# A change to a kernel

A Trainium2 kernel in raw Bass. Each change is traced through the code before it is run; then its result is given, and at the end why.

## The inputs

From the reference program:

~~~python
D_MODEL = 1024
BATCH = 1
SEQ = 512
DEPTH = 1
DEC_BATCH = 8
DEC_SEQ = 4
PAST_LEN = 4096
PAGE_SIZE = 128
ML_HEADS = 4
ML_DK = 128
ML_DV = 128
GLA_HEADS = 4
GLA_DK = 64
GLA_DV = 128
GLA_RANK = 16
GLA_TAU = 16.0
MIX_WIDTH = ML_HEADS * ML_DV + GLA_HEADS * GLA_DV
CHUNK = 64
N_MEM = 256
XA_HEADS = 4
XA_DH = D_MODEL // XA_HEADS
D_FF = 2816
EPS = 1e-6
IN_SIZES = (ML_HEADS * ML_DK, ML_HEADS * ML_DK, ML_HEADS * ML_DV, ML_HEADS, ML_HEADS, ML_HEADS * ML_DV,
            GLA_HEADS * GLA_DK, GLA_HEADS * GLA_DK, GLA_HEADS * GLA_DV, GLA_RANK, GLA_HEADS * GLA_DV)
D_IN = sum(IN_SIZES)
kernel_name = 'hymba_mlstm_gla_macaron_memxattn_step'
~~~

The reference program's inputs, by name, type and shape:

~~~text
x_prompt: float32 [1, 512, 1024]
x_sample: float32 [8, 4, 1024]
mem_prompt: float32 [1, 256, 1024]
cache_mem_k: float32 [1, 8, 256, 4, 256]
cache_mem_v: float32 [1, 8, 256, 4, 256]
state_mlstm_c: float32 [1, 8, 4, 128, 128]
state_mlstm_n: float32 [1, 8, 4, 128]
state_mlstm_m: float32 [1, 8, 4]
state_gla_s: float32 [1, 8, 4, 64, 128]
ffn1_norm_g: float32 [1, 1024]
ffn1_w_gate: float32 [1, 1024, 2816]
ffn1_w_up: float32 [1, 1024, 2816]
ffn1_w_down: float32 [1, 2816, 1024]
mix_norm_g: float32 [1, 1024]
w_in: float32 [1, 1024, 3608]
mlstm_b_i: float32 [1, 4]
mlstm_b_f: float32 [1, 4]
mlstm_out_g: float32 [1, 512]
gla_w_a2: float32 [1, 16, 256]
gla_b_a: float32 [1, 256]
gla_out_g: float32 [1, 512]
w_out: float32 [1, 1024, 1024]
xattn_norm_g: float32 [1, 1024]
mem_norm_g: float32 [1, 1024]
xattn_w_q: float32 [1, 1024, 1024]
xattn_w_k: float32 [1, 1024, 1024]
xattn_w_v: float32 [1, 1024, 1024]
xattn_w_o: float32 [1, 1024, 1024]
ffn2_norm_g: float32 [1, 1024]
ffn2_w_gate: float32 [1, 1024, 2816]
ffn2_w_up: float32 [1, 1024, 2816]
ffn2_w_down: float32 [1, 2816, 1024]
final_norm_g: float32 [1024]
~~~

## The kernel

This version passes the check below. Parts that the changes do not touch are left out, as marked.

~~~python
import concourse.bass as bass
from concourse import mybir
from contextlib import ExitStack
D = 1024
ND = D // 128
TP, B, TS = 512, 8, 4
NS = B * TS
T = TP + NS
HT = T // 2
FF = 2816
NF = FF // 128
H, DK, DV, GK = 4, 128, 128, 64
# ... lines 13 to 20 left out
COL_MQ, COL_MI, COL_MF, COL_MO, COL_GQ, COL_GA, COL_GG = 0, 1536, 1540, 1544, 2056, 3080, 3096
# ... lines 22 to 29 left out
HALF = UNIT // 2
F32, F32R = mybir.dt.float32, mybir.dt.float32r
ALU, ACT, AX = mybir.AluOpType, mybir.ActivationFunctionType, mybir.AxisListType
def build(nc, a, o):
    ctx = ExitStack()
    with ctx:
        sems = {}
        def sem(name):
            if name not in sems:
                sems[name] = ctx.enter_context(nc.semaphore(name))
            return sems[name]
# ... lines 41 to 56 left out
        AT_SLOTS = AT_W - 4 * 4 * HALF
        AT_RING = AT_SLOTS + 10 * 4 * HALF
        slots, p = at("slots", [128, 10, HALF], AT_SLOTS)
# ... lines 60 to 99 left out
        cols, p = at("cols", [128, NC, 3, H], p)
# ... lines 101 to 275 left out
        P1, P2, P3, P4, P5, P6, P7, W11, W12, W21, W22 = range(11)
        N_PLAIN = 4
        COMBO = {P1: 0, P2: 2, P3: 1, P4: 6, P5: 3, P6: 5, P7: 4}
        SLOT = {P1: 0, P6: 0, P3: 1, P2: 1, P4: 2, P7: 3, P5: 4, W11: 0, W12: 1, W22: 2, W21: 3}
        CHUNKS = ((0, 4), (8, 3), (14, 4))
        JOBS = []
        for n in range(2):
            for c, (k0, nq) in enumerate(CHUNKS):
                for t in range(nq):
                    if t or not c:
                        JOBS.append(("gate", n, c, t))
                    JOBS.append(("up", n, c, t))
                if c + 1 < len(CHUNKS):
                    JOBS.append(("gate", n, c + 1, 0))
                JOBS += [("down", n, c, m) for m in range(4)]
                if c + 1 < len(CHUNKS):
                    pass
        N_JOB = len(JOBS) // 2
        SEQ, GROUPS = [], []
        for n in range(2):
            base_ = len(SEQ)
            for J in range(N_JOB * n, N_JOB * n + N_PLAIN):
                SEQ += [(J, W11), (J, W21), (J, W12), (J, W22)]
            pairs = [(k, k + 1) for k in range(base_, base_ + 4 * N_PLAIN, 2)]
            for J in range(N_JOB * n + N_PLAIN, N_JOB * (n + 1)):
                k = len(SEQ)
                if J == N_JOB * n + N_PLAIN:
                    SEQ += [(J, P1)]
                elif JOBS[J][0] == "down" and JOBS[J - 1][0] == "up":
                    SEQ += [(J - 1, P3), (J, P1)]
                else:
                    SEQ += [(J, P1), (J - 1, P3)]
                pairs += [(k,)] if J == N_JOB * n + N_PLAIN else [(k, k + 1)]
                k = len(SEQ)
                SEQ += [(J, P6), (J, P5), (J, P7), (J, P2), (J, P4)]
                pairs += [(k, k + 1), (k + 2, k + 3), (k + 4,)]
            pairs += [(len(SEQ),)]
            SEQ += [(N_JOB * (n + 1) - 1, P3)]
            GROUPS += pairs
        N_PROD = len(SEQ) // 2
        AT = {jp: i for i, jp in enumerate(SEQ)}
        assert N_JOB % 2 == 0 and N_PROD == 7 * N_JOB - 3 * N_PLAIN
        RING_AT = (0, 0)
        CHAIN = [k for k in range(len(SEQ)) if SEQ[k][1] in (P1, P6, P7)]
        CHAIN_NO = {SEQ[k]: q for q, k in enumerate(CHAIN)}
        def plain(J):
            return J % N_JOB < N_PLAIN
        def nth(J):
            return J // N_JOB * (N_JOB - N_PLAIN) + J % N_JOB - N_PLAIN + 1
        N_NTH = N_JOB - N_PLAIN
        TILE_NO, SILU_NO, q = {}, {}, 0
        for J in range(2 * N_JOB):
            for m in range(2):
                if plain(J) and (JOBS[J][0], m) != ("up", 1):
                    TILE_NO[J, m] = len(TILE_NO) + 1
            if JOBS[J][0] == "gate":
                SILU_NO[J] = (q + 1, q + (1 if plain(J) else 2))
                q = SILU_NO[J][1]
        def gate_of_quad(J):
            return max(j for j in range(J + 1) if JOBS[j][0] == "gate" and JOBS[j][1:] == JOBS[J][1:])
        def half_size(J):
            return 128 * (CHUNKS[JOBS[J][2]][1] if JOBS[J][0] == "down" else 4)
        GROUPS = [g for pair_ in GROUPS for g in
                  ([pair_] if len({half_size(SEQ[k][0]) for k in pair_}) == 1 else [(k,) for k in pair_])]
        GROUP_OF = {k: g for g in range(len(GROUPS)) for k in GROUPS[g]}
        G_FIRST = [GROUP_OF[N_PROD * n] for n in range(2)] + [len(GROUPS)]
        def quad_of(J):
            return NF // 2 * JOBS[J][1] + CHUNKS[JOBS[J][2]][0] // 2 + JOBS[J][3]
        SUM_NO = {}
        for k in range(len(SEQ)):
            if SEQ[k][1] in (P1, P2):
                SUM_NO[SEQ[k][0], P6 if SEQ[k][1] == P1 else P3] = len(SUM_NO) + 1
# ... lines 348 to 353 left out
        def two(a_, b_):
            stop = b_ + 1 if b_ > a_ else b_ - 1
            return slice(a_, stop if stop >= 0 else None, b_ - a_)
        def sources(g):
            q = [slot_of(*SEQ[k]) for k in GROUPS[g]]
            hs = half_size(SEQ[GROUPS[g][0]][0])
            if len(q) == 1:
                return slots[:, q[0], 0:hs]
            return slots[:, two(q[0], q[1]), 0:hs]
        def ring_part(g, part):
            q = [ring_slot(k) for k in GROUPS[g]]
            hs = half_size(SEQ[GROUPS[g][0]][0])
# ... lines 366 to 370 left out
        def y_bank(J):
            return x_bank(J) + (2 if JOBS[J][0] == "down" else 1)
        def z_bank(J):
            return x_bank(J) + (1 if JOBS[J][0] == "down" else 2)
        def bank_of(J, p_):
            return x_bank(J) if p_ in (P1, P6, P7, P4) else y_bank(J) if p_ in (P5, P3) else z_bank(J)
        def part_of(J, p_):
            if p_ == P7:
                return part3[:, :]
            return parts[:, J % 2, (1 if p_ == P1 else 0) if JOBS[J][0] != "down" else (0 if p_ == P1 else 1), :]
        def adders_to(J):
            return sum(JOBS[j][0] != "gate" and not plain(j) for j in range(J + 1))
        def all_adders():
            return adders_to(2 * N_JOB - 1)
# ... lines 385 to 391 left out
        gate = [by_row(a["ffn1_w_gate"]), by_row(a["ffn2_w_gate"])]
        up = [by_row(a["ffn1_w_up"]), by_row(a["ffn2_w_up"])]
        down = [by_row(a["ffn1_w_down"]), by_row(a["ffn2_w_down"])]
        def last_up(n):
            return max(J for J in range(N_JOB * n, N_JOB * (n + 1)) if JOBS[J][0] == "up")
        LAST_UP = CHUNKS[-1][1] - 1
        mem_k_out = o["mem_k"][0, 0].rearrange("(mb p) h d -> p mb (h d)", p=128)
        mem_v_out = o["mem_v"][0, 0].rearrange("(mb p) h d -> p mb (h d)", p=128)
        block = ctx.enter_context(nc.Block())
        @block.sync
        def _(sp):
            raw_ready = [sem(f"raw_ready{n}") for n in range(4)]
            lo_done = sem("lo_done")
            sp.dma_start(const[:, 0:C_LEVEL], a["consts"][:, 0:C_LEVEL]).then_inc(sem("const_in"), 16)
            for c in range(NC):
                sp.dma_start(xp_nat[:, c, :], a["x_prompt"][0, c * L:(c + 1) * L, :]).then_inc(sem(f"x_in{c}"), 16)
            def load(slot, src, free):
                if free is not None:
                    sp.wait_ge(lo_done, free)
                kts, cols = src.shape[1], src.shape[2]
                dst = raw[slot][:, 0:kts * cols].rearrange("p (k c) -> p k c", k=kts)
                sp.dma_start(dst, src).then_inc(raw_ready[slot], 16)
            def load_job(J):
                kind, n, c, t = JOBS[J]
                k0, nq = CHUNKS[c]
                b_, nk = 5 * (J % 2), half_size(J) // 128
                if kind == "down":
                    src = [down[n][:, k0:k0 + 2 * nq, 128 * (2 * t + m):128 * (2 * t + m) + 128] for m in range(2)]
                else:
                    src = [(gate if kind == "gate" else up)[n][:, :, 128 * (k0 + t + nq * m):128 * (k0 + t + nq * m) + 128]
                           for m in range(2)]
                def block(q):
                    return slots[:, b_ + q, 0:128 * nk].rearrange("p (k c) -> p k c", c=128)
                if n and J % N_JOB < 2:
                    sp.wait_ge(lo_done, N_UNIT)
                if plain(J):
                    for q, (m, h), name in ((0, (0, 0), "main"), (3, (1, 0), "main"), (1, (0, 1), "job"), (2, (1, 1), "job")):
                        if J % N_JOB >= 2:
                            sp.wait_ge(sem("prod_lo"), below(J - 2, {0: W11, 3: W21, 1: W12, 2: W22}[q]))
                        sp.dma_start(block(q), src[m][:, h * nk:(h + 1) * nk, :]).then_inc(sem(f"{name}_in{J % 2}"), 16)
                    return
                if plain(J - 2):
                    sp.wait_ge(sem("prod_lo"), below(J - 2, W21))
                else:
                    sp.wait_ge(sem("prod_lo"), max(below(J - 2, P5), below(J - 2, P7)))
                for q in (3, 4):
                    sp.dma_start(block(q), src[1][:, 0:nk, :]).then_inc(sem(f"left_in{J % 2}"), 16)
                if plain(J - 2):
# ... lines 440 to 450 stand in the diff
            def load_blocks(w, u0, bodies, col, step=512):
                with sp.Fori(0, bodies) as i:
                    for k in range(4):
                        load((u0 + k) % 4, w[:, :, bass.ds(i * step + (col + 128 * k), 128)], i * 4 + (u0 + k - 3))
            def load_first(u, src):
                J = N_JOB - 1
                if u == 0:
                    sp.wait_ge(sem("prod_lo"), max(below(J, P5), below(J, P7)))
                if u == 1:
                    sp.wait_ge(sem("prod_lo"), below(J, P6))
                    sp.wait_ge(sem("slot_sums"), SUM_NO[J, P3])
                if u == 2:
                    sp.wait_ge(sem("prod_lo"), max(below(J, P3), below(J, P4)))
                if u == 3:
                    sp.wait_ge(sem("prod_mm"), N_PROD)
                if src is not None:
                    load(u, src, None)
            for J in range(N_JOB):
# ... lines 469 to 472 left out
            sp.dma_start(gate_unit[:, :, :], w_in[:, :, COL_MI:COL_MI + 128]).then_inc(sem("gate_i_in"), 16)
            sp.wait_ge(sem("gate_i_in"), 16)
            sp.dma_start(gate_unit[:, :, 32:32 + H], w_in[:, :, COL_MF:COL_MF + H])\
              .then_inc(raw_ready[(U_IN + 1) % 4], 16)
            for k in range(8):
                src = w_in[:, :, COL_GQ + 128 * k:COL_GQ + 128 * k + 128]
                if k < 2:
                    load_first(Z_GQ + k, src)
                else:
                    load((Z_GQ + k) % 4, src, Z_GQ + k - 3)
# ... lines 483 to 491 left out
            for J in range(N_JOB, 2 * N_JOB):
                load_job(J)
            for c in range(NC):
                sp.wait_ge(sem("y_act"), c + 1)
                sp.wait_ge(sem("y_dve"), c + 1)
                sp.dma_start(o["y_prompt"][0, c * L:(c + 1) * L, :], yf_tok[:, c, :]).then_inc(sem("y_out"), 16)
            sp.wait_ge(sem("y_act"), NC + 1)
            sp.wait_ge(sem("y_dve"), NC + 1)
            sp.dma_start(o["y_sample"].rearrange("b t d -> (b t) d"), yf_s[:, :]).then_inc(sem("y_out"), 16)
            sp.wait_ge(sem("y_out"), 16 * (NC + 1))
        @block.gpsimd
        def _(pool):
            steps = [0]
            def link(ins):
                steps[0] += 1
                ins.then_inc(sem("pool_chain"), 1)
                pool.wait_ge(sem("pool_chain"), steps[0])
            pool.wait_ge(sem("x_in3"), 16)
            pool.dma_start(const[:, C_LEVEL:], a["consts"][:, C_LEVEL:]).then_inc(sem("small_in"), 16)
            pool.dma_start(sel[:, :, :], a["sel"].rearrange("h (k p) -> h k p", k=H)).then_inc(sem("small_in"), 16)
            pool.dma_start(a2w[:, :], a["gla_w_a2"][0]).then_inc(sem("small_in"), 16)
            pool.dma_start(gate_b[0:H, :], a["mlstm_b_i"].rearrange("a h -> h a")).then_inc(sem("small_in"), 16)
# ... lines 514 to 534 stand in the diff
            pool.wait_ge(sem("norm_inv"), 2)
            pool.memset(lv_acc[:, :, :, :], 0.0).then_inc(sem("zeros_set"), 1)
            c_in = a["state_mlstm_c"][0].rearrange("b h k v -> h k b v")
            s_in = a["state_gla_s"][0].rearrange("b (p r) k v -> p (r k) b v", r=2)
            c_out = o["mlstm_c_s"][0].rearrange("b h k v -> h k b v")
            s_out = o["gla_s_s"][0].rearrange("b (p r) k v -> p (r k) b v", r=2)
            pool.wait_ge(sem("pe_unit"), U_IN + NZ)
            pool.wait_ge(sem("rows_made"), 1)
            for h in range(H):
                pool.dma_start(ring[:, h, :, :], c_in[h]).then_inc(sem("state_in"), 16)
            pool.wait_ge(sem("levels_done"), 1)
            pool.dma_start(s_nrow[:, :], a["state_mlstm_n"][0].rearrange("b h k -> (b h) k"))\
                .then_inc(sem("n_in"), 16)
            for pr in range(2):
                pool.dma_start(gla_ring[:, pr, :, :], s_in[pr]).then_inc(sem("gla_in"), 16)
            pool.memset(s_st[64:128, 0:H:2, :], 0.0).then_inc(sem("zeros_set"), 1)
# ... lines 551 to 589 left out
            def load_cache(src, b, buf):
                pool.dma_start(kv[buf][:, :, :], src[0, b].rearrange("(mb p) h d -> p mb (h d)", p=128))\
# ... lines 592 to 601 left out
            pool.wait_ge(sem("mem_kT_mm"), 2)
            pool.wait_ge(sem("k_stored"), 16)
            load_cache(a["cache_mem_k"], 3, K_BUF[3])
            for b in range(4, B):
                pool.wait_ge(sem("kT_mm"), 4 * (b - 3))
                load_cache(a["cache_mem_k"], b, K_BUF[b])
            pool.wait_ge(sem("kT_mm"), 4 * 5)
            load_cache(a["cache_mem_v"], 0, V_BUF[0])
            pool.wait_ge(sem("sc_mm"), NC)
            pool.wait_ge(sem("q_padded"), 1)
            for b in range(1, 4):
                load_cache(a["cache_mem_v"], b, V_BUF[b])
            for b in range(4, 7):
                pool.wait_ge(sem("kT_mm"), 4 * (b + 2))
                load_cache(a["cache_mem_v"], b, V_BUF[b])
# ... lines 617 to 624 stand in the diff
            pe_unit, evac = sem("pe_unit"), sem("evac")
            steps = [0]
            def link(ins):
                steps[0] += 1
                ins.then_inc(sem("act_chain"), 1)
                act.wait_ge(sem("act_chain"), steps[0])
            def split(u0, i=0, per=0):
                act.wait_ge(raw_ready[u0 % 4], 16 * (u0 // 4 + 1) + i * (4 * per))
                if u0 < 2:
                    act.wait_ge(sem("prod_mm"), 1 + max(k for k in range(N_PROD) if ring_slot(k) in ((1, 2), (3, 4))[u0]))
                else:
                    act.wait_ge(pe_unit, i * per + (u0 - 1))
                act.activation(w_hi[u0 % 2][:, :], raw[u0 % 4][:, :], ACT.Copy).then_inc(sem("hi_done"), 1)
            def square(r, src, ready, value, i=0, per=0):
                act.wait_ge(ready, value)
                if r >= 2:
                    act.wait_ge(sem("acc_done"), i * per + (r - 1))
                act.activation(sq[r % 2][:, :], src, ACT.Square).then_inc(sem("sq_done"), 1)
# ... lines 643 to 653 left out
                   .then_inc(sem("xnh_done"), 1)
            act.dma_start(xs_nat[:, :], a["x_sample"].rearrange("b t d -> (b t) d")).then_inc(sem("xs_in"), 16)
            rows_of = [("ffn1_norm_g", G_FFN1, 8), ("mix_norm_g", G_MIX, 8), ("xattn_norm_g", G_XA, 8),
                       ("ffn2_norm_g", G_FFN2, 8), ("final_norm_g", G_FIN, 8),
                       ("mem_norm_g", G_MEM, 8), ("mlstm_out_g", G_ML, 4), ("gla_out_g", G_GLA, 4), ("gla_b_a", G_BA, 2)]
            for name, g, n in rows_of:
                src = a[name] if name == "final_norm_g" else a[name][0]
                act.dma_start(gain_rows[g:g + n, :], src.rearrange("(n p) -> n p", p=128))\
                    .then_inc(sem("gains_in"), 16)
            act.preload_act_table_set(LOG_EXP)
            def x_square(c):
                n = L if c < NC else NS
                src = xp_nat[:, c, :] if c < NC else xs_nat[:, :]
                link(act.activation(x_junk[0:n, :], src, ACT.Square, accum_out=x_ss[0:n, c:c + 1]))
            def split_hi(g):
# ... lines 669 to 681 stand in the diff
                    act.wait_ge(sem("prod_mm"), last_ - 4)
                elif last_ >= N_PROD:
                    act.wait_ge(pe_unit, N_UNIT - (1 if last_ - N_PROD < 2 else 0))
                act.activation(ring_part(g, 0), sources(g), ACT.Copy).then_inc(sem("prod_hi"), 1)
            def xs_hi_of(n, j, part):
                lo, hi = ((0, 3), (3, 7))[part]
                act.wait_ge(sem("xf_made"), 16 * n + 4 * j + (1, 4)[part])
                act.activation(xs_hi[:, lo:hi, j, :], xf8[:, lo + 1:hi + 1, :], ACT.Copy).then_inc(sem("xs_hi_done"), 1)
            def plain_silu(J):
                act.wait_ge(sem("tile_read"), TILE_NO[J, 1])
                act.activation(gt[:, :, :], gt[:, :, :], ACT.Silu).then_inc(sem("silu_done"), 1)
            def product_done(k):
                J, p_ = SEQ[k]
                kind, n, c, t = JOBS[J]
                if p_ in (P1, P6, P7):
                    act.wait_ge(sem("prod_mm"), k + 1)
                    if nth(J) > 2 and p_ != P7:
                        act.wait_ge(sem("fs_read"), nth(J) - 2)
                    if nth(J) > 1 and p_ == P7:
                        act.wait_ge(sem("c22_read"), nth(J) - 1)
                    act.activation(part_of(J, p_), ps[:, x_bank(J), 0:HT], ACT.Copy, scale=-1.0 if p_ == P7 else 1.0)\
                       .then_inc(sem("part_made"), 1)
                if p_ == P4 and kind == "gate":
# ... lines 705 to 708 left out
            def gate_rest(J):
                act.wait_ge(sem("fs_read"), nth(J))
# ... lines 711 to 719 left out
            def tile_done(J, m):
                n, d = JOBS[J][1], 2 * JOBS[J][3] + m
                if n == 0:
                    norm_hi(G_MIX, d, sem("fs_read"), nth(J))
                    square(d, x[:, d, :], sem("fs_read"), nth(J))
                else:
                    square(24 + d, x[:, d, :], sem("fs_read"), nth(J))
            def kind_at(k, p_, kind):
                return 0 <= k < 2 * N_PROD and SEQ[k][1] == p_ and JOBS[SEQ[k][0]][0] == kind
            def ffn(n):
                first, end, after = N_PROD * n, N_PROD * (n + 1), N_PROD * n + 4 * N_PLAIN
                act.preload_act_table(ACT.Silu)
                for k in range(first, end + 4):
                    J = SEQ[k][0] if k < after else None
                    if first <= k < end and k >= after:
                        product_done(k)
                    if kind_at(k, P3, "up") and SEQ[k][0] == last_up(n):
                        h_hi(SEQ[k][0], 0)
                        h_hi(SEQ[k][0], 1)
                    if k + 5 < end:
# ... lines 740 to 742 left out
                    if k < after:
                        if (k - first) % 4 == 3 and JOBS[J][0] == "gate":
# ... lines 745 to 748 left out
                    if k - first in (8, 16):
                        h_hi(N_JOB * n + (k - first) // 4 - 1, 0)
                        h_hi(N_JOB * n + (k - first) // 4 - 1, 1)
                    if n == 0 and k == end - 1:
                        split(U_IN)
                    if after <= k - 5 < end and kind_at(k - 5, P3, "gate"):
                        gate_rest(SEQ[k - 5][0])
                    if after <= k - 3 < end and kind_at(k - 3, P3, "up") and SEQ[k - 3][0] != last_up(n):
                        h_hi(SEQ[k - 3][0], 0)
                    if after <= k - 5 < end and kind_at(k - 5, P3, "up") and SEQ[k - 5][0] != last_up(n):
                        h_hi(SEQ[k - 5][0], 1)
                    for m in range(2):
                        if first <= k - 1 - 2 * m < end - 1 and kind_at(k - 1 - 2 * m, P3, "down")\
# ... lines 762 to 784 left out
            J = N_JOB - 1
# ... lines 786 to 821 left out
            def kv_evac(n):
                act.wait_ge(pe_unit, U_KV + 4 * n + 4)
                dst, q = (mem_k_nat, mem_v_nat)[n // 2], 2 * (B_KV[n] % 4)
                cols = slice(512 * (n % 2), 512 * (n % 2) + 512)
                act.activation(dst[:, 0, cols], ps[:, q, :], ACT.Copy, scale=mem_r[:, 0, 0:1])
                act.activation(dst[:, 1, cols], ps[:, q + 1, :], ACT.Copy, scale=mem_r[:, 0, 1:2]).then_inc(evac, 1)
# ... lines 828 to 844 left out
            for k in range(NZ):
# ... lines 846 to 867 left out
                if k == S_ROWS:
                    act.wait_ge(sem("rows_made"), 1)
                    for dst, src, scale in ((R_WI, R_WI, 1.0), (R_EM, R_M, -1.0), (R_WL, R_WL, 1.0)):
                        act.activation(rows[:, dst, :], rows[:, src, :], ACT.Exp, scale=scale)\
# ... lines 872 to 880 left out
            def key_tokens(c):
# ... lines 882 to 884 left out
                for h in range(H):
                    ins = act.activation(kw_tok[:, h, :], ps[:, 4, h * DK:(h + 1) * DK], ACT.Copy,
                                         scale=cols[:, c, 1, h:h + 1])
# ... lines 888 to 1046 left out
        @block.vector
        def _(dve):
# ... lines 1049 to 1058 left out
            def add_square(r):
# ... lines 1060 to 1063 left out
                else:
                    dve.wait_ge(sem("acc_done"), r)
                    dve.tensor_tensor(acc[:, :], acc[:, :], sq[r % 2][:, :], ALU.add).then_inc(sem("acc_done"), 1)
# ... lines 1067 to 1072 left out
            link(dve.memset(acc[:, TP:T], 0.0))
            for c in range(NC):
                if c == 3:
                    dve.wait_ge(sem("gain_mm"), 1)
                    dve.tensor_copy(gains[:, :], ps[:, 0, 256:256 + N_GAIN])
                    dve.tensor_copy(x[:, :, TP:T], ps[:, 0, 0:ND * NS].rearrange("p (d t) -> p d t", d=ND))\
                       .then_inc(sem("xs_made"), 1)
                dve.wait_ge(sem("xT_mm"), c + 1)
                dve.tensor_copy(x[:, 4:8, c * L:(c + 1) * L], ps[:, 2 * c + 1, :].rearrange("p (d t) -> p d t", d=4))\
                   .then_inc(sem("x_dve"), 1)
            def split_lo(g):
                dve.wait_ge(sem("prod_hi"), g + 1)
                dve.tensor_tensor(ring_part(g, 1), sources(g), ring_part(g, 0).bitcast(F32), ALU.subtract)\
                   .then_inc(sem("prod_lo"), 1)
                for k in GROUPS[g]:
                    J, p_ = SEQ[k]
# ... lines 1089 to 1095 stand in the diff
                        dve.wait_ge(sem("prod_lo"), g + 1)
# ... lines 1097 to 1102 stand in the diff
                dve.wait_ge(sem("xs_hi_done"), 8 * n + 2 * j + part + 1)
                dve.tensor_tensor(xs_lo[:, lo:hi, j, :], xf8[:, lo + 1:hi + 1, :], xs_hi[:, lo:hi, j, :].bitcast(F32),
                                  ALU.subtract).then_inc(sem("xs_lo_done"), 1)
            def negative_sum(buf, out, a_, b_):
                return dve.scalar_tensor_tensor(out=buf[:, out], in0=buf[:, a_], scalar=-1.0, in1=buf[:, b_],
                                                op0=ALU.mult, op1=ALU.subtract)
            def xf_of(n, gain, j):
                if j or n:
                    dve.wait_ge(sem("xs_lo_done"), 8 * n + 2 * j)
                dve.scalar_tensor_tensor(out=xf8[:, 1::-1, :], in0=halves(x[:, j, :]),
                                         scalar=gains[:, gain + j:gain + j + 1], in1=rhalf, op0=ALU.mult, op1=ALU.mult)
                dve.scalar_tensor_tensor(out=xf8[:, 3:1:-1, :], in0=halves(x[:, j + 4, :]),
                                         scalar=gains[:, gain + j + 4:gain + j + 5], in1=rhalf, op0=ALU.mult, op1=ALU.mult)\
                   .then_inc(sem("xf_made"), 1)
            def xf_sums(n, j):
                dve.wait_ge(sem("xf_made"), 16 * n + 4 * j + 1)
# ... lines 1119 to 1126 left out
            def plain_out(J, m):
                b_ = x_bank(J) + 2 * m
                dve.wait_ge(sem("prod_mm"), AT[J, (W12, W22)[m]] + 1)
                if JOBS[J][0] == "gate":
                    dve.tensor_tensor(two_of(gt, m), ps[:, b_:b_ + 2, 0:HT], rhalf, ALU.mult).then_inc(sem("tile_read"), 1)
                else:
                    dve.tensor_tensor(two_of(hf8, m), ps[:, b_:b_ + 2, 0:HT], two_of(gt, m), ALU.mult)\
# ... lines 1134 to 1138 left out
            def evac_left(J):
                dve.wait_ge(sem("part_made"), CHAIN_NO[J, P6] + 1)
                xt = x_pair(JOBS[J][3])[:, 0:2, :]
                link(dve.scalar_tensor_tensor(out=xt, in0=parts[:, J % 2, :, :], scalar=0.5, in1=xt,
                                              op0=ALU.mult, op1=ALU.add))
            def evac_c22(J):
                kind = JOBS[J][0]
                Y = ps[:, y_bank(J), 0:HT]
                dve.wait_ge(sem("part_made"), CHAIN_NO[J, P7] + 1)
                dve.wait_ge(sem("prod_mm"), AT[J, P5] + 1)
                if kind == "down":
                    xt = x_pair(JOBS[J][3])[:, 3, :]
                    link(dve.tensor_tensor(part3[:, :], part3[:, :], Y, ALU.subtract))
                    ins = dve.scalar_tensor_tensor(out=xt, in0=part3[:, :], scalar=0.5, in1=xt, op0=ALU.mult, op1=ALU.add)
                else:
                    ins = dve.tensor_tensor((gt if kind == "gate" else hf8)[:, 2, :], part3[:, :], Y, ALU.subtract)
                ins.then_inc(sem("c22_read"), 1)
            def evac_x(J, k):
                kind, X = JOBS[J][0], ps[:, x_bank(J), 0:HT]
                if kind == "gate":
                    return
                dve.wait_ge(sem("prod_mm"), k + 1)
                if kind == "down":
                    xt = x_pair(JOBS[J][3])[:, 2, :]
                    dve.scalar_tensor_tensor(out=xt, in0=X, scalar=-0.5, in1=xt, op0=ALU.mult, op1=ALU.add)\
# ... lines 1164 to 1168 left out
            def evac_fs(J, k):
                kind, q = JOBS[J][0], x_bank(J) + 1
                FS = ps[:, q:q + 2, 0:HT]
                dve.wait_ge(sem("prod_mm"), k + 1)
                if kind == "down":
                    xt = x_pair(JOBS[J][3])[:, 0:2, :]
                    dve.scalar_tensor_tensor(out=xt, in0=FS, scalar=0.5, in1=xt, op0=ALU.mult, op1=ALU.add)\
                       .then_inc(sem("fs_read"), 1)
                else:
                    dve.wait_ge(sem("part_made"), CHAIN_NO[J, P6] + 1)
                    dve.tensor_tensor((gt if kind == "gate" else hf8)[:, 0:2, :], FS, parts[:, J % 2, :, :], ALU.add)\
                       .then_inc(sem("fs_read"), 1)
            def h_of(J):
                dve.wait_ge(sem("fs_read"), nth(J))
# ... lines 1183 to 1199 left out
            def final_gain(q, d, lo, hi):
                dve.tensor_scalar(yf[:, d, lo:hi], x[:, d, lo:hi], gains[:, G_FIN + d:G_FIN + d + 1], None, ALU.mult)\
                   .then_inc(sem("yf_done"), q)
            def tile_done(J, m):
                n, d = JOBS[J][1], 2 * JOBS[J][3] + m
                dve.wait_ge(sem("fs_read"), nth(J))
                if n == 0:
                    norm_lo(1, G_MIX, d)
                    add_square(d)
                else:
                    final_gain(1, d, 0, T)
                    add_square(24 + d)
            def kind_at(k, p_, kind):
                return 0 <= k < 2 * N_PROD and SEQ[k][1] == p_ and JOBS[SEQ[k][0]][0] == kind
            def ffn(n):
                first, end, after = N_PROD * n, N_PROD * (n + 1), N_PROD * n + 4 * N_PLAIN
                gain = (G_FFN1, G_FFN2)[n]
                for k in range(first, end + 4):
                    if k + 4 < end and k > first:
                        g = GROUP_OF[k + 4]
                        if GROUPS[g][-1] == k + 4:
                            split_lo(g)
                    if k < after:
                        J, q = SEQ[k][0], (k - first) % 4
                        if q >= 2:
                            plain_out(J, q - 2)
                        if q == 3 and JOBS[J][0] == "up":
                            h_sums(J)
                        if q == 0 and JOBS[J][0] == "up":
                            plain_scale(J - 1)
                        j, step_ = divmod(k - first - 1, 3)
                        if k > first and j < 4:
                            if step_ == 0:
                                xf_of(n, gain, j)
                            if step_ == 1:
                                xf_sums(n, j)
# ... lines 1236 to 1238 left out
                    if k - first in (9, 17):
                        h_lo(N_JOB * n + (k - first) // 4 - 1, 0)
                    if k - first in (10, 18):
                        h_lo(N_JOB * n + (k - first) // 4 - 1, 1)
                    if after <= k - 1 < end:
                        J, p_ = SEQ[k - 1]
                        if p_ == P6 and JOBS[J][0] == "down":
                            evac_left(J)
                        if p_ == P7:
                            evac_c22(J)
                    if after <= k < end:
                        J, p_ = SEQ[k]
                        if p_ == P4:
                            evac_x(J, k)
                        if p_ == P3:
                            evac_fs(J, k)
                            if JOBS[J][0] == "up" and J == last_up(n):
                                h_of(J)
# ... lines 1257 to 1262 stand in the diff
                        h_of(SEQ[k - 1][0])
                    if after <= k - 2 < end and kind_at(k - 2, P3, "up") and SEQ[k - 2][0] != last_up(n):
                        h_sums(SEQ[k - 2][0])
                    if after <= k - 4 < end and kind_at(k - 4, P3, "up") and SEQ[k - 4][0] != last_up(n):
                        h_lo(SEQ[k - 4][0], 0)
                    if after <= k - 6 < end and kind_at(k - 6, P3, "up") and SEQ[k - 6][0] != last_up(n):
                        h_lo(SEQ[k - 6][0], 1)
                    for m in range(2):
                        if after <= k - 1 - 2 * m < end - 1 and kind_at(k - 1 - 2 * m, P3, "down")\
                           and JOBS[SEQ[k - 1 - 2 * m][0]][1:3] == (n, 2):
                            tile_done(SEQ[k - 1 - 2 * m][0], m)
            split_lo(0)
            for d in range(5):
                norm_lo(0, G_FFN1, d)
            split_lo(1)
# ... lines 1278 to 1293 left out
            def add_block(d, buf, scale):
                dve.scalar_tensor_tensor(out=halves(x[:, d, :].rearrange("p a t -> p (a t)")), in0=pair(buf),
                                         scalar=scale, in1=halves(x[:, d, :].rearrange("p a t -> p (a t)")),
                                         op0=ALU.mult, op1=ALU.add).then_inc(evac, 1)
# ... lines 1298 to 1331 left out
            def make_decay():
# ... lines 1333 to 1335 left out
                for n in range(2):
                    ins = dve.tensor_tensor_scan(decay[:, n, :], restart, lv_e[:, n, :], 0.0, ALU.mult, ALU.add)
                link(ins)
            def level_diff(n):
# ... lines 1340 to 1342 left out
                if half <= 16:
                    dst = lv_e[:, :, :].rearrange("p f t -> p (f t)").rearrange("p (b t) -> p b t", t=2 * half)
                    src = decay[:, :, :].rearrange("p f t -> p (f t)").rearrange("p (b t) -> p b t", t=2 * half)
                    dve.tensor_tensor(dst, src, src[:, :, half - 1:half].broadcast_to(list(src.shape)),
                                      ALU.subtract).then_inc(sem("lv_diff"), 1)
                else:
                    dst = lv_e[:, :, 0:TP].rearrange("p f (b t) -> p f b t", t=2 * half)
                    src = decay[:, :, 0:TP].rearrange("p f (b t) -> p f b t", t=2 * half)
                    dve.tensor_tensor(dst, src, src[:, :, :, half - 1:half].broadcast_to(list(src.shape)),
# ... lines 1352 to 1375 left out
            def level_sum():
# ... lines 1377 to 1390 left out
                link(dve.tensor_tensor(s_a, s_ta[:, 0, :], s_ta[:, 1, :], ALU.add))
                link(dve.tensor_tensor(s_a, s_a, s_ta[:, 2, :], ALU.add))
# ... lines 1393 to 1395 left out
            def into_chunk():
# ... lines 1397 to 1401 left out
                for n in range(2):
                    src = decay[:, n, 0:TP].rearrange("p (c t) -> p c t", c=NC)
                    dve.tensor_tensor(lv_e[:, n, 0:TP].rearrange("p (c t) -> p c t", c=NC),
                                      src[:, :, L - 1:L].broadcast_to([128, NC, L]), src, ALU.subtract)
                    src = decay[:, n, TP:T].rearrange("p (b t) -> p b t", b=B)
                    ins = dve.tensor_tensor(lv_e[:, n, TP:T].rearrange("p (b t) -> p b t", b=B),
                                            src[:, :, TS - 1:TS].broadcast_to([128, B, TS]), src, ALU.subtract)
# ... lines 1409 to 1417 left out
            def make_rows():
# ... lines 1419 to 1421 left out
                dve.tensor_tensor_scan(early(E_B), restart[0:H, :], early(E_W), 0.0, ALU.mult, ALU.add)
                dve.tensor_tensor_scan(early(E_M, 0, TP), early(E_W, 0, TP), early(E_U, 0, TP), 0.0, ALU.add, ALU.max)
# ... lines 1424 to 1427 left out
                link(dve.tensor_tensor_scan(scan_in[:, 2, :, :].rearrange("p b t -> p (b t)"),
                                            scan_in[:, 0, :, :].rearrange("p b t -> p (b t)"),
                                            scan_in[:, 1, :, :].rearrange("p b t -> p (b t)"), 0.0, ALU.add, ALU.max))
                link(dve.tensor_copy(early_seq(E_M), scan_in[:, 2, :, 1:]))
            def make_weight_rows():
# ... lines 1433 to 1440 left out
                dve.tensor_tensor(row(R_WI), row(R_WI), row(R_W), ALU.add)
                dve.tensor_tensor(by_chunk(R_WL), by_chunk(R_U), by_chunk(R_W)[:, :, L - 1:L].broadcast_to([H, NC, L]),
                                  ALU.add)
                dve.tensor_tensor(by_seq(R_WL), by_seq(R_U), by_seq(R_W)[:, :, TS - 1:TS].broadcast_to([H, B, TS]),
                                  ALU.add).then_inc(sem("rows_made"), 1)
# ... lines 1446 to 1450 left out
            for k in range(NZ):
# ... lines 1452 to 1456 left out
                if k == S_DECAY:
# ... lines 1458 to 1460 left out
                    for n in range(2):
                        ins = dve.tensor_scalar(halves(decay[:, n, :]), ps[:, 4 + 2 * n:6 + 2 * n, 0:HT],
                                                gains[:, G_BA + n:G_BA + n + 1], None, ALU.add)
                    ins.then_inc(sem("y_decay"), 1)
                    link(dve.tensor_reduce(of_head[:, :], ident.rearrange("p (h t) -> p h t", h=H), AX.X, ALU.add))
                    dve.tensor_tensor(of_half[:, :], of_head[:, 0:2], of_head[:, 2:4], ALU.add)
# ... lines 1467 to 1478 left out
                if k == S_LOG:
                    dve.tensor_scalar(early(E_U), z[0:H, Z_GATE, :], gate_b[0:H, 0:1], None, ALU.add)
                    dve.tensor_scalar(early(E_W), z[32:32 + H, Z_GATE, :], gate_b[32:32 + H, 0:1], None, ALU.add)\
# ... lines 1482 to 1489 left out
                if k == S_ROWS + 1:
                    dve.wait_ge(sem("cols_mm"), 1)
                    dve.tensor_copy(cols[:, :, 0, :], ps[:, 6, 0:12 * NC].rearrange("p (c r h) -> p c r h", c=NC, r=3)[:, :, 0, :])
                    dve.tensor_scalar(cols[:, :, 1, :], ps[:, 6, 0:12 * NC].rearrange("p (c r h) -> p c r h", c=NC, r=3)
                                      [:, :, 1, :], DK ** -0.5, None, ALU.mult)
                    dve.tensor_copy(cols[:, :, 2, :], ps[:, 6, 0:12 * NC].rearrange("p (c r h) -> p c r h", c=NC, r=3)[:, :, 2, :])
                    dve.tensor_copy(il[:, :, :], ps[:, 6, 64:64 + H * NC].rearrange("p (h c) -> p h c", h=H))\
                       .then_inc(sem("cols_made"), 1)
                    for mask in (causal, s_causal):
                        link(dve.tensor_scalar(mask, mask, -1.0, 1.0e30, ALU.add, ALU.mult))
# ... lines 1500 to 1505 left out
            def chunk_weights(c):
# ... lines 1507 to 1509 left out
                for h in range(H):
                    ins = dve.scalar_tensor_tensor(out=ew[:, h, :], in0=ps[:, 6, h * L:(h + 1) * L],
                                                   scalar=cols[:, c, 0, h:h + 1], in1=causal, op0=ALU.add, op1=ALU.min)
# ... lines 1513 to 1522 left out
            def chunk_dens(c):
# ... lines 1524 to 1530 left out
                link(dve.scalar_tensor_tensor(out=r2, in0=dn, scalar=-1.0,
                                              in1=cols[:, c, 2, :].rearrange("p (b h) -> p b h", b=2),
# ... lines 1533 to 1536 left out
            def state_mlstm(c):
                dve.wait_ge(sem("cn_mm"), c + 1)
                if c:
                    dve.wait_ge(sem("cn_done"), c)
                    for h in range(H):
                        ins = dve.scalar_tensor_tensor(out=cn_st[:, h, :], in0=cn_st[:, h, :], scalar=il[:, h, c:c + 1],
                                                       in1=sums(3)[:, h // 2, h % 2, :], op0=ALU.mult, op1=ALU.add)
# ... lines 1544 to 1546 left out
            def state_gla(c):
# ... lines 1548 to 1550 left out
                for h in range(H):
                    r = 64 * (h % 2)
                    new = ps[r:r + 64, 5, h * DV:(h + 1) * DV]
                    if c:
                        ins = dve.scalar_tensor_tensor(out=s_st[r:r + 64, h, :], in0=s_st[r:r + 64, h, :],
                                                       scalar=e_last[r:r + 64, h // 2, c:c + 1], in1=new,
                                                       op0=ALU.mult, op1=ALU.add)
# ... lines 1558 to 1589 left out
            def sample_stats():
# ... lines 1591 to 1595 left out
                dve.scalar_tensor_tensor(out=ew_s, in0=ps[:, 7, 0:NS], scalar=scol[:, 0:1], in1=s_causal, op0=ALU.add,
# ... lines 1597 to 1617 left out
            def own_values(n):
                src = (v_s[:, 0:DV], gv_s)[n]
                dve.tensor_tensor(v_own[n][:, :, :], src.unsqueeze(1).broadcast_to([128, B, DV]),
# ... lines 1621 to 1662 left out
            dve.tensor_tensor(s_n2[:, :, :].rearrange("p b h -> p h b"),
                              ps[:, 6, 0:H * B].rearrange("p (h b) -> p h b", h=H),
                              s_n2[:, :, :].rearrange("p b h -> p h b"), ALU.add).then_inc(sem("n_new"), 1)
# ... lines 1666 to 1675 left out
            def state_update(n):
# ... lines 1677 to 1692 left out
                dve.tensor_tensor(st, ps[:, q:q + 2, :], st, ALU.add).then_inc(evac, 1)
# ... lines 1694 to 1814 left out
            dve.tensor_tensor(acc[:, :], acc[:, :], sq[0][:, :], ALU.add).then_inc(sem("acc_done"), 1)
            for c in range(NC + 1):
                second_half(c)
        @block.tensor
        def _(pe):
# ... lines 1820 to 1855 left out
            def unit(u, buf, hi, lo, k0, nk, first, last, only=None, made=None, base_=0, half_=None):
                for j in (range(nk) if only is None else (only,)):
                    wh = w_hi[u % 2][:, 128 * j:128 * j + 128]
                    wl = w_lo[u % 2][:, 128 * j:128 * j + 128]
                    for n, (w, m) in enumerate(((wh, hi), (wl, hi), (wh, lo))):
                        if made is not None and n in (0, 2):
                            pe.wait_ge(made[n // 2], base_ + j + 1)
                        for half in (range(2) if half_ is None else (half_,)):
                            ins = mm(ps[:, 2 * (buf % 4) + half, 0:HT], w, m[:, k0 + j, half * HT:(half + 1) * HT],
                                     first and j == 0 and n == 0, last and j == nk - 1 and n == 2)
                if (only is None or only == nk - 1) and half_ != 0:
# ... lines 1867 to 1869 left out
            def first_two(u0, b0, hi, lo, made, base_, g):
                pe.wait_ge(lo_done, u0 + 1)
                pe.wait_ge(sem("x_read"), adders_to(N_JOB - 2))
# ... lines 1873 to 1892 left out
            def plain_product(i):
                J, p_ = SEQ[i]
                n, m, kh = JOBS[J][1], int(p_ in (W21, W22)), int(p_ in (W12, W22))
                pe.wait_ge(sem("prod_lo"), GROUP_OF[i] + 1)
                if kh == 0 and J % N_JOB >= 2:
# ... lines 1898 to 1906 left out
                if kh == 0 and n == 1 and J % N_JOB < 2:
                    pe.wait_ge(evac, B_N4 - 2 + 2 * (J % 2) + m)
                wh, wl = ring_w[:, ring_slot(i), 0, :], ring_w[:, ring_slot(i), 1, :]
                for j in range(4):
                    cols_, d = slice(128 * j, 128 * j + 128), 4 * kh + j
                    for q, (w, xe) in enumerate(((wh, xe_hi), (wl, xe_hi), (wh, xe_lo))):
                        if J % N_JOB == 0 and q != 1:
# ... lines 1914 to 1918 left out
            def product(i):
                J, p_ = SEQ[i]
                kind, n, c, t = JOBS[J]
                nk = half_size(J) // 128
                pe.wait_ge(sem("prod_lo"), GROUP_OF[i] + 1)
                if plain(J - 2):
                    if p_ == P1:
# ... lines 1926 to 1929 left out
                else:
                    if p_ == P1:
                        if JOBS[J - 2][0] == "gate":
# ... lines 1933 to 1935 left out
                    if p_ in (P5, P2):
                        pe.wait_ge(sem("fs_read"), nth(J) - 2)
                if p_ == P6:
                    pe.wait_ge(sem("part_made"), CHAIN_NO[J, P1] + 1)
                if p_ == P7:
                    pe.wait_ge(sem("part_made"), CHAIN_NO[J, P6] + 1)
                if p_ == P4:
                    pe.wait_ge(sem("part_made"), CHAIN_NO[J, P7] + 1)
                if p_ == P3:
                    pe.wait_ge(sem("c22_read"), nth(J))
                dst, m = ps[:, bank_of(J, p_), 0:HT], COMBO[p_]
                wh, wl = ring_w[:, ring_slot(i), 0, :], ring_w[:, ring_slot(i), 1, :]
                start = p_ in (P1, P5, P2)
                for j in range(nk):
                    if kind == "down":
                        if j == nk - 1:
                            h_ready(NF // 2 * n + (CHUNKS[c][0] // 2 + CHUNKS[c][1] - 1), m)
                        hi, lo = hs[:, j, 0, m, :], hs[:, j, 1, m, :]
                    else:
                        if J % N_JOB == N_PLAIN:
# ... lines 1956 to 1960 left out
                    ins = mm(dst, wh[:, cols_], lo, False, j == nk - 1, not start)
# ... lines 1962 to 2220 left out
            for u in range(16):
# ... lines 2222 to 2225 left out
                for kt in range(2):
                    k = 2 * (u % 4) + kt
                    cols = slice(512 * kt, 512 * kt + 512)
                    for mb in range(2):
                        dst, toks = ps[:, 2 * (buf % 4) + mb, :], slice(128 * mb, 128 * mb + 128)
                        mm(dst, mem_hi[:, k, toks], w_hi[u % 2][:, cols], k == 0, False)
                        mm(dst, mem_hi[:, k, toks], w_lo[u % 2][:, cols], False, False)
                        ins = mm(dst, mem_lo[:, k, toks], w_hi[u % 2][:, cols], False, k == 7)
# ... lines 2234 to 2359 left out
            for i in range(N_PROD, 2 * N_PROD):
# ... lines 2361 to 2365 left out
                if SEQ[i] in ((2 * N_JOB - 1, P2), (2 * N_JOB - 1, P4)):
# ... lines 2367 to 2419 left out
def kernel(**inputs):
# ... lines 2421 to 2428 left out
    for name, value in given.items():
        arrays[f"in_{name}"] = value
        a[name] = nc.dram_tensor(f"in_{name}", value.shape, _mybir.dt.from_np(value.dtype), kind="ExternalInput").ap()
    for name, shape in _OUTS:
        o[name] = nc.dram_tensor(f"out_{name}", shape, _mybir.dt.float32, kind="ExternalOutput").ap()
# ... lines 2434 to 2436 left out
~~~

## The check

Each version is built for the chip and then run in the instruction-level simulator with its race detector on. The run must end, and the outputs must be finite and agree with the reference within bounds. A version can fail by a data race, a semaphore race, a deadlock, NaN or inf, wrong values, a read of memory that it has not written, or a refusal by the build. The simulator fills memory that was never written with NaN and refuses most reads of bytes that still belong to an earlier tile.

## Change 1, to the kernel above

~~~diff
--- before.py
+++ after.py
@@ -440,11 +440,11 @@
                     sp.wait_ge(sem("prod_lo"), below(J - 2, W22))
                 else:
                     sp.wait_ge(sem("prod_lo"), max(below(J - 2, P4), below(J - 2, P5)))
-                sp.dma_start(block(2), src[1][:, nk:2 * nk, :]).then_inc(sem(f"main_in{J % 2}"), 16)
+                sp.dma_start(block(2), src[1][:, nk:2 * nk, :]).then_inc(sem(f"left_in{J % 2}"), 16)
                 if not plain(J - 2):
                     sp.wait_ge(sem("prod_lo"), below(J - 2, P6))
                     sp.wait_ge(sem("slot_sums"), SUM_NO[J - 2, P3])
-                sp.dma_start(block(0), src[0][:, 0:nk, :]).then_inc(sem(f"main_in{J % 2}"), 16)
+                sp.dma_start(block(0), src[0][:, 0:nk, :]).then_inc(sem(f"left_in{J % 2}"), 16)
                 if not plain(J - 2):
                     sp.wait_ge(sem("prod_lo"), below(J - 2, P3))
                 sp.dma_start(block(1), src[0][:, nk:2 * nk, :]).then_inc(sem(f"job_in{J % 2}"), 16)
@@ -514,21 +514,6 @@
             pool.dma_start(gate_b[32:32 + H, :], a["mlstm_b_f"].rearrange("a h -> h a")).then_inc(sem("small_in"), 16)
             pool.dma_start(m0[:, :], a["state_mlstm_m"][0].rearrange("b h -> h b"),
                            allow_slow_non_contiguous=True).then_inc(sem("small_in"), 16)
-            def add_on_load(J):
-                kind, n, c, t = JOBS[J]
-                k0, nq = CHUNKS[c]
-                b_, nk = 5 * (J % 2), half_size(J) // 128
-                if kind == "down":
-                    cols = [down[n][:, k0:k0 + 2 * nq, 128 * (2 * t + m):128 * (2 * t + m) + 128] for m in range(2)]
-                else:
-                    cols = [(gate if kind == "gate" else up)[n][:, :, 128 * (k0 + t + nq * m):128 * (k0 + t + nq * m) + 128]
-                            for m in range(2)]
-                pool.wait_ge(sem(f"left_in{J % 2}"), 32 * ((nth(J) + 1) // 2))
-                for q, src in ((4, cols[1][:, nk:2 * nk, :]), (3, cols[0][:, 0:nk, :])):
-                    pool.dma_start(slots[:, b_ + q, 0:128 * nk].rearrange("p (k c) -> p k c", c=128), src,
-                                   accum_op=ALU.add).then_inc(sem(f"sum_in{J % 2}"), 16)
-            for J in range(N_PLAIN, N_JOB):
-                add_on_load(J)
             pool.wait_ge(sem("evac"), B_IN)
             pool.memset(gla_a[64:128, :, :, 0:64], 0.0).then_inc(sem("zeros_set"), 1)
             pool.wait_ge(sem("zeros_set"), 1)
@@ -617,8 +602,6 @@
             pool.wait_ge(sem("av_mm"), NC)
             pool.wait_ge(sem("v_stored"), 16)
             load_cache(a["cache_mem_v"], 7, V_BUF[7])
-            for J in range(N_JOB + N_PLAIN, 2 * N_JOB):
-                add_on_load(J)
         @block.scalar
         def _(act):
             raw_ready = [sem(f"raw_ready{n}") for n in range(4)]
@@ -669,13 +652,15 @@
                 last_ = GROUPS[g][-1]
                 for k in GROUPS[g]:
                     J, p_ = SEQ[k]
-                    if p_ in (P1, P4, W11, W21):
-                        act.wait_ge(sem(f"main_in{J % 2}"), 32 * (J // 2 + 1))
+                    if p_ in (W11, W21):
+                        act.wait_ge(sem(f"main_in{J % 2}"), 32 * (J % N_JOB // 2 + 1 + N_PLAIN // 2 * (J // N_JOB)))
+                    elif p_ in (P1, P4):
+                        act.wait_ge(sem(f"left_in{J % 2}"), 64 * ((nth(J) + 1) // 2))
                     elif p_ in (P2, W12, W22):
                         act.wait_ge(sem(f"job_in{J % 2}"), 16 * (J // 2 + 1 + N_PLAIN // 2 * (J // N_JOB)
                                                                  + min(J % N_JOB // 2 + 1, N_PLAIN // 2)))
                     elif p_ in (P5, P7):
-                        act.wait_ge(sem(f"sum_in{J % 2}"), 32 * ((nth(J) + 1) // 2))
+                        act.wait_ge(sem("s13_made"), nth(J))
                     else:
                         act.wait_ge(sem("slot_sums"), SUM_NO[J, p_])
                 if last_ % N_PROD >= 5:
@@ -1089,7 +1074,7 @@
                     b_, hs = 5 * (J % 2), half_size(J)
                     if p_ == P1:
                         dve.wait_ge(sem("prod_lo"), g + 1)
-                        dve.wait_ge(sem(f"sum_in{J % 2}"), 32 * ((nth(J) + 1) // 2))
+                        dve.wait_ge(sem("s13_made"), nth(J))
                         dve.tensor_tensor(slots[:, b_, 0:hs], slots[:, b_, 0:hs], slots[:, b_ + 4, 0:hs], ALU.add)\
                            .then_inc(sem("slot_sums"), 1)
                     if p_ == P2:
@@ -1097,6 +1082,11 @@
                         dve.wait_ge(sem("slot_sums"), SUM_NO[J, P6])
                         dve.tensor_tensor(slots[:, b_ + 1, 0:hs], slots[:, b_ + 1, 0:hs], slots[:, b_, 0:hs], ALU.add)\
                            .then_inc(sem("slot_sums"), 1)
+            def add_left(J):
+                b_, hs_ = 5 * (J % 2), half_size(J)
+                dve.wait_ge(sem(f"left_in{J % 2}"), 64 * ((nth(J) + 1) // 2))
+                dve.tensor_tensor(slots[:, b_ + 3:b_ + 5, 0:hs_], slots[:, b_ + 3:b_ + 5, 0:hs_],
+                                  slots[:, b_:b_ + 3:2, 0:hs_], ALU.add).then_inc(sem("s13_made"), 1)
             rhalf = rinv[:, :].rearrange("p (h t) -> p h t", h=2)
             def xs_lo_of(n, j, part):
                 lo, hi = ((0, 3), (3, 7))[part]
@@ -1257,6 +1247,10 @@
                                 h_sums(J)
                                 h_lo(J, 0)
                                 h_lo(J, 1)
+                    if k == after - 5:
+                        add_left(N_JOB * n + N_PLAIN)
+                    if after <= k < end and SEQ[k][1] == P5 and SEQ[k][0] + 1 < N_JOB * (n + 1):
+                        add_left(SEQ[k][0] + 1)
                     if n == 0 and k == end:
                         split(U_IN)
                     if after <= k - 1 < end and kind_at(k - 1, P3, "up") and SEQ[k - 1][0] != last_up(n):
~~~

### Trace

1. Hunks in order.
   - SP `load_job`: blocks 2 and 0 of a non-plain job now increment `left_in{J%2}` instead of `main_in`.
   - Pool: `add_on_load` and both call loops are removed, and with them every increment of `sum_in`.
   - ACT `split_hi`: W11/W21 get a new `main_in` count, P1/P4 wait on `left_in`, and P5/P7 wait on `s13_made`.
   - DVE `split_lo`, P1 branch: the `sum_in` wait becomes `s13_made >= nth(J)`.
   - DVE: new `add_left(J)` writes slots b+3 and b+4, reads slots b and b+2, and increments `s13_made`.
   - DVE `ffn`: calls at `k == after - 5` and, for job J+1, where `SEQ[k][1] == P5`.

2. Job list. Per n, chunk 0 gives jobs 0 to 7, job 8 is gate (c=1), 9 to 12 are down c=0, and 13 to 17 are up, gate, up, gate, up. Job 18 is gate (c=2,t=0), 19 to 22 are down c=1, 23 to 29 are up and gate of c=2, and 30 to 33 are down c=2. Hence N_JOB = 34 and N_PROD = 7*34-12 = 226, and `after` for n=0 is 16.

3. Do the `left_in` counts match? Blocks 3, 4, 2 and 0 give 4*16 = 64 per job. J=4: nth 1, wait 64*1. J=6: nth 3, wait 128. J=38: nth 31, wait 64*16 after the fifteen even jobs 4..32. They match. Job J+2 starts loading blocks 3 and 4 only after `below(J, P5)` and `below(J, P7)`, whose high splits wait on `s13_made`, which follows the full 64. So the two jobs' DMAs are never both filling one wait, which is the partial-count hazard that the Trainium skill's DMA page describes.

4. `main_in` is now plain only, 32 per job. J=0: 32. J=2: 64. J=34: 32*(0+1+2) = 96. J=36: 128. The producers give exactly these. `job_in` is untouched: 32 per plain job, 16 per other job.

5. Are the sums the same values? The old code added `cols[1][:, nk:2 * nk, :]` into slot 4 and `cols[0][:, 0:nk, :]` into slot 3. The new one adds slot b+2 (`src[1][:, nk:2 * nk, :]`) into b+4 and slot b (`src[0][:, 0:nk, :]`) into b+3. `b_:b_ + 3:2` is {0,2} or {5,7}; the destination is {3,4} or {8,9}. Shapes are [128,2,hs] on all three operands, SBUF fp32, all starting at partition 0, so the quadrant rule for two SBUF inputs holds. Values agree provided slot b is still raw, before the P1 branch adds slot b+4 into it.

6. The P1 branch enforces that with `dve.wait_ge(sem("s13_made"), nth(J))`. But the only increment of `s13_made` is on DVE itself, in `add_left`. An in-order stream that waits on its own later instruction never continues, so each `add_left(J)` must be emitted before the `split_lo` holding (J, P1).

7. First trip: J=4. (4,P1) is at index 16 as a lone group, split at k=12. `add_left(4)` is at k = after-5 = 11. Emitted first; good.

8. Second trip: J=5. Job 4 occupies P1 16, P6 17, P5 18, P7 19, P2 20, P4 21. The pair (5,P1),(4,P3) is at 22,23, one group because both half sizes are 512. Its last index is 23, so the split comes at k=19; `add_left(5)` at k=18. Good.

9. General trip: the pair of J starts at s = 22+7*(J-5), with P6 s+2, P5 s+3, P7 s+4, P2 s+5, P4 s+6, and the next pair at s+7, s+8. `add_left(J+1)` comes at k=s+3. A paired group ends at s+8 and is split at k=s+4, one iteration later. What if the pair is broken up? Then a group ending at s+7 is split at k=s+3, the very iteration of `add_left`.

10. Do pairs get broken? `[pair_] if len({half_size(...)}) == 1 else [(k,) for k in pair_]` splits pairs of unequal size. `half_size` of a down job of chunk 1 is 128*3 = 384; all others are 512. Job 19 is the first such down job. Its predecessor, job 18, is a gate, so the `else` branch emits `(J, P1), (J - 1, P3)`: (19,P1) at 22+98 = 120, (18,P3) at 121. Sizes are {384, 512}, hence groups (120,) and (121,).

11. Iteration k=116 for n=0. Job 18 starts at 113, so SEQ[116] = (18,P5). The body begins with `if k + 4 < end and k > first`, with `GROUP_OF[120]` last index 120, so `split_lo` of (120,) runs. It waits `prod_hi`, subtracts, increments `prod_lo`, then in the P1 branch waits `s13_made >= nth(19) = 16`. At that point the calls made are jobs 4..18, the last at k=109 for job 18, giving 15. `add_left(19)` stands further down the same body, after the evac block. DVE cannot reach it.

12. Could another engine lift `s13_made` to 16? ACT only waits on it, and Pool and SP do not name it in the diff. The wait was `sum_in` before, filled by Pool, independent of DVE's order; that independence is gone. The left-out lines of the DVE loop (1236 to 1238) precede the new calls in the body but also follow the split, so they could not help.

13. Same shape again: job 23 (up, 512) after job 22 (down, 384) also breaks its pair with P1 first, and n=1 repeats both.

14. Other places: J+1's left loads at `add_left` time need P4, P5, P6 and P7 of J-1, already split by then, and the `slot_sums` count of J-1's P2 branch, raised before P4's split, so no earlier stall. Slot b+2 is reloaded only after `below(J, P4)` and P5, which follow `s13_made`. No race or earlier fault appears.

15. Weighing: values, counts and races close. The forecast is a certain hang on every schedule, with DVE stopped at `s13_made >= 16` in the first FFN at k=116, since the increment lies behind the wait on the same in-order engine.

Verdict before the run: it deadlocks (chance of passing: 3 in 100).

### Result

The version deadlocked.

~~~text
DeadlockException: Deadlock detected!
simulate(): machine quiescent with 18 timeline(s) still parked — deadlock:
  core 0 I-1109: parked on SemWait { wait: SyncWait { sync_type: semaphore, id: 124, ant_name: Some("evac"), wait_mode: sem_ge_imm, wait_value: Some(2), wait_reg: None }, receive_overhead_ns: 35 }
  core 0 I-1722: parked on SemWait { wait: SyncWait { sync_type: semaphore, id: 117, ant_name: Some("slot_sums"), wait_mode: sem_ge_imm, wait_value: Some(31), wait_reg: None }, receive_overhead_ns: 4 }
  core 0 I-355: parked on SemWait { wait: SyncWait { sync_type: semaphore, id: 114, ant_name: Some("prod_lo"), wait_mode: sem_ge_imm, wait_value: Some(70), wait_reg: None }, receive_overhead_ns: 0 }
  core 0 I-4279: parked on SemWait { wait: SyncWait { sync_type: semaphore, id: 172, ant_name: Some("s13_made"), wait_mode: sem_ge_imm, wait_value: Some(16), wait_reg: None }, receive_overhead_ns: 7 }
[cut]
~~~

## Trying a fix

Steps 10 and 11 found this fault. The message parks I-4279 on `s13_made` at 16, which is nth(19). `slot_sums` at 31, parked in I-1722, is the sum that (19,P1) makes behind that wait. A repair must emit `add_left(J + 1)` before the same iteration's `split_lo`.

~~~diff
--- before.py
+++ after.py
@@ -1206,4 +1206,6 @@
                 gain = (G_FFN1, G_FFN2)[n]
                 for k in range(first, end + 4):
+                    if after <= k < end and SEQ[k][1] == P5 and SEQ[k][0] + 1 < N_JOB * (n + 1):
+                        add_left(SEQ[k][0] + 1)
                     if k + 4 < end and k > first:
                         g = GROUP_OF[k + 4]
@@ -1250,6 +1252,4 @@
                     if k == after - 5:
                         add_left(N_JOB * n + N_PLAIN)
-                    if after <= k < end and SEQ[k][1] == P5 and SEQ[k][0] + 1 < N_JOB * (n + 1):
-                        add_left(SEQ[k][0] + 1)
                     if n == 0 and k == end:
                         split(U_IN)
~~~

At k=116 `add_left(19)` now precedes the split of (19,P1); job 23 and the second FFN are covered by the same line. The new risk is that the add now waits for its loads ahead of that iteration's split. Those loads need only splits of job J-1 and earlier, the last of them at index s-1 and split at k=s-5, so no cycle forms. Counts and slot reuse stay as traced. A hidden second fault in the second FFN remains a small risk. Chance of passing: 89 in 100.

The patched version passed the check.

The run confirms that no engine stays parked and that the outputs agree; the patched version was not run on a chip. The patch cures the fault and undoes no part of the change. The split and any evacuation of that iteration now stand behind the add and its wait for `left_in`. The forecast's claim about which splits the loads need rests on `below`, whose definition is left out.

## Why change 1 failed

For a semaphore that only one in-order engine raises, each increment must be emitted before that engine's own wait for it; the Trainium skill's page "PSUM — Partial Sum Buffer" gives the VectorE queue as strict FIFO, and the rest follows from the code's order. Before the change the Pool queue's DMAs raised `sum_in`, so no later DVE instruction had to raise what the DVE wait counts. A chip would hang too (not run), since nothing else printed raises `s13_made`.

The trace in hindsight. Steps 9 to 11 decided it: the general trip, the pair broken by unequal sizes, and the split one iteration early. Recounted without a difference: 34 jobs, 226 products, (19, P1) at 120, (18, P5) at 116, and the `left_in` and `main_in` totals.

Step 13 named a second place, job 23 after job 22: `split_lo` for (23, P1) and `add_left(23)` both fall at k = 144. The failing run never reached it, and the moved call removes it too. The call for the first non-plain job could stay at `after - 5`, since its split comes at k = 12, one iteration later.

Steps 3 and 14 rest on `below`, whose definition is left out. That the changed values and counts are sound is supported by the patched version, which keeps them and passed.

To carry over. When a sum moves from another engine's DMA onto the engine that already waits for it, check for every trip that the increment is emitted before the wait, above all where groups of unequal size are split and the wait comes one iteration earlier.
